# A change to a kernel

A Trainium2 kernel in Tile for eight cores. Each change is traced through the code before it is run; then its result is given, and at the end why.

## The inputs

From the reference program:

~~~python
D_MODEL = 2048
BATCH = 1
SEQ = 256
DEPTH = 2
CHUNK = 64
N_GROUPS = 4
W_G = D_MODEL // N_GROUPS
D_MIX = N_GROUPS * W_G
GMLP_BLOCK = 128
GMLP_HEADS = 4
GMLP_HEAD_DIM = W_G // GMLP_HEADS
MLA_NOPE = 128
MLA_ROPE = 64
MLA_V = 128
MLA_HEADS = W_G // MLA_V
Q_LORA = 3 * D_MODEL // 16
KV_LORA = D_MODEL // 8
ROPE_THETA = 10000.0
Q_BLOCK = 128
SCONV_K = 3
CONF_K = 31
D_FF = 11 * D_MODEL // 4
FFN_K = 3
LN_EPS = 1e-5
RMS_EPS = 1e-6
ALPHA = (2.0 * DEPTH) ** 0.25
BETA = (8.0 * DEPTH) ** -0.25
IN_WIDTHS = (2 * W_G, Q_LORA, KV_LORA, MLA_ROPE, W_G, W_G, W_G, 2 * W_G)
IN_COLS = sum(IN_WIDTHS)
IN_SPLITS = tuple(sum(IN_WIDTHS[:i + 1]) for i in range(len(IN_WIDTHS) - 1))
kernel_name = "hybrid_headgroup_streaming_encoder"
~~~

The reference program's inputs, by name, type and shape, before any split over the cores:

~~~text
x: bfloat16 [1, 256, 2048]
c: bfloat16 [1, 2048]
w_mod: bfloat16 [2, 2048, 12288]
b_mod: bfloat16 [2, 12288]
w_in: bfloat16 [2, 2048, 4288]
gmlp_ln_g: bfloat16 [2, 512]
gmlp_ln_b: bfloat16 [2, 512]
gmlp_w_s: bfloat16 [2, 4, 128, 128]
gmlp_b_s: bfloat16 [2, 4, 128]
mla_q_norm: bfloat16 [2, 384]
mla_w_uq: bfloat16 [2, 384, 768]
mla_kv_norm: bfloat16 [2, 256]
mla_w_ukv: bfloat16 [2, 256, 1024]
sconv_w: bfloat16 [2, 3, 512]
conf_w_dw: bfloat16 [2, 31, 512]
conf_b_dw: bfloat16 [2, 512]
conf_ln_g: bfloat16 [2, 512]
conf_ln_b: bfloat16 [2, 512]
w_out: bfloat16 [2, 2048, 2048]
post_mix_g: bfloat16 [2, 2048]
post_mix_b: bfloat16 [2, 2048]
ffn_w_up: bfloat16 [2, 2048, 11264]
ffn_w_conv: bfloat16 [2, 3, 5632]
ffn_b_conv: bfloat16 [2, 5632]
ffn_w_down: bfloat16 [2, 5632, 2048]
post_ffn_g: bfloat16 [2, 2048]
post_ffn_b: bfloat16 [2, 2048]
~~~

## The kernel

This version passes the check below. Parts that the changes do not touch are left out, as marked.

~~~python
import math
import numpy as np
import concourse.bass as bass
from concourse import mybir
BF = mybir.dt.bfloat16
FH = mybir.dt.float16
F32 = mybir.dt.float32
ALU = mybir.AluOpType
ACT = mybir.ActivationFunctionType
AX = mybir.AxisListType
ALL = ("core_a", "core_b", "hbm")
HEAD = ("core_a", "core_b")
GROUPS = [list(range(8))]
D = 2048
T = 128
NH = 2
DEPTH = 2
ALPHA = (2.0 * DEPTH) ** 0.25
GC = 0.7978845608028654
NEG = -1e30
def input_shard_spec():
    last8 = (None, ALL)
# ... lines 23 to 43 left out
def _tables():
# ... lines 45 to 50 left out
    cs = np.concatenate([cos, cos, -sin, sin], 0)
    rope = np.concatenate([c4, s4, cs], 1).astype(np.float32)
    perm = np.zeros((128, 8, 128), np.float32)
    for m in range(64):
        for dst, src in ((m, m), (64 + m, (m + 32) % 64)):
            perm[96 + src % 8, src // 8, dst] = 1.0
    ident = np.eye(128, dtype=np.float32)
    mask = np.zeros((128, 256), np.float32)
# ... lines 59 to 62 left out
    sel[64:96, 1] = 1.0 / 256
    sel[0:64, 2] = 1.0 / 512
    sel[0, 3] = 0.0
    sel[:, 4] = 1.0
    f32 = np.concatenate([rope, ident], 1)
    b16 = np.concatenate([ident, perm.reshape(128, 1024), mask, sel], 1)
    return f32, b16
class K:
    pass
def kernel(tc, ins, outs):
    nc = tc.nc
    out = outs[0]
    f32np, b16np = _tables()
    tabf_d = nc.inline_tensor(f32np, name="tabf")
    tabb_d = nc.inline_tensor(b16np, name="tabb")
    pid = nc.sync.partition_id()
    V, S, P, PE = nc.vector, nc.scalar, nc.gpsimd, nc.tensor
    import contextlib
    with contextlib.ExitStack() as es:
        cp = es.enter_context(tc.sbuf_pool(name="cp", bufs=1))
        wp = es.enter_context(tc.sbuf_pool(name="wp", bufs=1))
        ap_ = es.enter_context(tc.sbuf_pool(name="ap", bufs=2))
        psb = es.enter_context(tc.psum_pool(name="psb", bufs=4))
        pss = es.enter_context(tc.psum_pool(name="pss", bufs=4))
        def ct(shape, dt, name):
            return cp.tile(shape, dt, name=name)
        def at(shape, dt, tag, bufs=1):
            return ap_.tile(shape, dt, name=tag, tag=tag, bufs=bufs)
        def big(shape=(128, 512), dt=F32):
            return psb.tile(list(shape), dt, name="big", tag="big")
        def small(shape, dt=F32):
            return pss.tile(list(shape), dt, name="small", tag="small")
        S.preload_act_table_set("natural_log_exp_and_others")
        def collect(dst, src, pat, stream, kind="repeat"):
            with tc.collective(
                replica_groups=GROUPS, shared_outs=[dst], sems=1, stream=stream
            ) as cc:
                (rs,) = cc.sems
                inc = cc.remote_dma_broadcast_einops(dst, src, remote_sem=rs, **{kind: pat})
                cc.wait_inc(rs, inc, acquire=[dst])
        wloads = []
        def wdma(o, i):
            ins_ = nc.sync.dma_start(out=o, in_=i)
            if len(wloads) >= 3:
                tc.add_manual_dep(
                    ins_.ins,
                    wloads[-3].ins.name,
                    mybir.DependencyInfo(mybir.DependencyClass.Sync, mybir.DependencyReason.DATA),
                    reason="window",
                )
            wloads.append(ins_)
            return ins_
        cT = ct([128, 16], BF, "cT")
        nc.sync.dma_start(out=cT[:], in_=ins["c"][0].rearrange("(p k) -> p k", k=16))
        xin = ct([128, 2, 256], BF, "xin")
        nc.sync.dma_start(out=xin[:], in_=ins["x"][0].rearrange("(h p) d -> p h d", p=128))
        modw = {}
        def load_mod(l, m):
            v = ins["w_mod"][l].rearrange("(p k) c -> p k c", k=16)
            modw[l, m] = []
            for q in range(2):
                w = wp.tile([128, 8, 256], BF, name="wmod", tag="wmod", bufs=3)
                wdma(w[:], v[:, 8 * q : 8 * q + 8, bass.ds(pid * 256 + m * 2048, 256)])
                modw[l, m].append(w)
        tabb = ct([128, 128 + 1024 + 256 + 8], BF, "tabb")
        P.dma_start(out=tabb[:], in_=tabb_d[:, :])
        tabf = ct([128, 896], F32, "tabf")
        S.dma_start(out=tabf[:], in_=tabf_d[:, :])
        C4, S4, CS = tabf[:, 0:256], tabf[:, 256:512], tabf[:, 512:768]
        identf = tabf[:, 768:896]
        identb = tabb[:, 0:128]
        perm = tabb[:, 128:1152].rearrange("p (r m) -> p r m", r=8)
        mkq, mkk = tabb[:, 1152:1280], tabb[:, 1280:1408]
        selb = tabb[:, 1408:1416]
        load_mod(0, 0)
        load_mod(0, 1)
        vr = ct([20, 256], BF, "vr")
        spid = S.partition_id()
        for l in range(2):
            S.dma_start(
                out=vr[6 * l : 6 * l + 6, :],
                in_=ins["b_mod"][l].rearrange("(m c) -> m c", m=6)[:, bass.ds(spid * 256, 256)],
            )
        for i, nm in enumerate(["post_mix_g", "post_mix_b", "post_ffn_g", "post_ffn_b"]):
            S.dma_start(out=vr[12 + 2 * i : 14 + 2 * i, :], in_=ins[nm][:, :])
        cr = ct([72, 128], BF, "cr")
        V.memset(cr[:], 0.0)
        for l in range(2):
            S.dma_start(out=cr[31 * l : 31 * l + 31, 0:64], in_=ins["conf_w_dw"][l])
            S.dma_start(out=cr[31 * l + 28 : 31 * l + 31, 64:128], in_=ins["sconv_w"][l])
        for i, nm in enumerate(["gmlp_ln_g", "conf_b_dw", "conf_ln_g", "conf_ln_b"]):
            S.dma_start(out=cr[62 + 2 * i : 64 + 2 * i, 0:64], in_=ins[nm][:, :])
        fr = ct([8, 704], BF, "fr")
        for l in range(2):
            S.dma_start(out=fr[3 * l : 3 * l + 3, :], in_=ins["ffn_w_conv"][l])
        S.dma_start(out=fr[6:8, :], in_=ins["ffn_b_conv"][:, :])
        ws_in = ct([128, 2, 128], BF, "ws_in")
        for l in range(2):
            S.dma_start(out=ws_in[:, l, :], in_=ins["gmlp_w_s"][l, 0])
        bsr = ct([128, 2, 128], BF, "bsr")
        V.memset(bsr[:], 0.0)
        S.dma_start(out=bsr[0:1, :, :], in_=ins["gmlp_b_s"][:, 0, :].unsqueeze(0))
        gb_b = ct([128, 2, 64], BF, "gb_b")
        S.dma_start(out=gb_b[:], in_=ins["gmlp_ln_b"][:, :].unsqueeze(0).broadcast_to([128, 2, 64]))
        gn = ct([128, 2, 8], BF, "gn")
        V.memset(gn[:], 0.0)
        for l in range(2):
            S.dma_start(out=gn[0:48, l, :], in_=ins["mla_q_norm"][l].rearrange("(r p) -> p r", p=48))
            S.dma_start(out=gn[64:96, l, :], in_=ins["mla_kv_norm"][l].rearrange("(r p) -> p r", p=32))
        w_in_t, w_o_t, w_q_t, w_k_t = [], [], [], []
        def load_win(l):
            w = wp.tile([128, 16, 552], BF, name="win", tag="win", bufs=1)
            V.memset(w[:, :, 496:512], 0.0)
            v = ins["w_in"][l].rearrange("(k p) c -> p k c", p=128)
            segs = [
                (448, 1024, 48, 48), (512, 1408, 32, 32), (544, 1664, 8, 8),
                (0, 0, 64, 64), (64, 1728, 64, 64), (128, 3776, 64, 64), (192, 2240, 64, 64),
                (256, 3264, 64, 64), (320, 2752, 64, 64), (384, 512, 64, 64),
            ]
            for dst, base, mul, n in segs:
                wdma(w[:, :, dst : dst + n], v[:, :, bass.ds(pid * mul + base, n)])
            w_in_t.append(w)
        def load_mla(l):
            wq = wp.tile([128, 8, 384], FH, name="wq", tag="wq", bufs=1)
            wk = wp.tile([128, 8, 192], FH, name="wk", tag="wk", bufs=1)
            wr = wp.tile([128, 8, 192], BF, name="wr", tag="wr", bufs=1)
            V.memset(wq[:], 0.0)
            V.memset(wk[:], 0.0)
            v = ins["mla_w_uq"][l].rearrange("(r p) c -> p r c", p=48)
            wdma(wr[0:48], v)
            kv = ins["mla_w_ukv"][l].rearrange("(r p) c -> p r c", p=32)
            h = pid // 2
            wdma(wr[64:96, :, 0:128], kv[:, :, bass.ds(h * 256, 128)])
            wdma(wr[64:96, :, 128:192], kv[:, :, bass.ds(h * 128 + pid * 64 + 128, 64)])
            g = gn[0:48, l, :].unsqueeze(2).broadcast_to([48, 8, 192])
            V.tensor_tensor(wq[0:48, :, 0:192], wr[0:48], g, ALU.mult)
            gk = gn[64:96, l, :].unsqueeze(2).broadcast_to([32, 8, 192])
            V.tensor_tensor(wk[64:96, :, :], wr[64:96, :, :], gk, ALU.mult)
            V.tensor_copy(wq[0:48, :, 192:256], wq[0:48, :, 128:192])
            for o in (256, 320):
                V.tensor_copy(wq[0:48, :, o : o + 32], wq[0:48, :, 160:192])
                V.tensor_copy(wq[0:48, :, o + 32 : o + 64], wq[0:48, :, 128:160])
            w_q_t.append(wq)
            w_k_t.append(wk)
        def load_wout(l):
            w = wp.tile([128, 8, 2, 256], BF, name="wo", tag="wo", bufs=1)
            for j, half, grp in ((0, 0, 0), (0, 1, 2), (1, 0, 3), (1, 1, 1)):
                wdma(
                    w[64 * half : 64 * half + 64, :, j, :],
                    ins["w_out"][l, 512 * grp : 512 * grp + 512, :].rearrange("(r p) c -> p r c", p=64),
                )
            w_o_t.append(w)
        def load_up(l):
            v = ins["ffn_w_up"][l].rearrange("(k p) c -> p k c", p=128)
            ch = []
            for q in range(4):
                w = wp.tile([128, 4, 2, 704], BF, name="wup", tag="wup", bufs=4)
                for g in range(2):
                    wdma(w[:, :, g, :], v[:, 4 * q : 4 * q + 4, bass.ds(pid * 704 + g * 5632, 704)])
                ch.append(w)
            return ch
        def combine_up(ch):
            w = wp.tile([128, 16, 2, 64], BF, name="wcomb", tag="wcomb", bufs=1)
            for q in range(4):
                V.tensor_copy(w[:, 4 * q : 4 * q + 4, :, :], ch[q][:, :, :, 640:704])
            return w
        wd_last = ct([128, 2048], BF, "wdl")
        P.memset(wd_last[64:128, :], 0.0)
        def load_down(l):
            v = ins["ffn_w_down"][l]
            ch = []
            for q in range(5):
                w = wp.tile([128, 2048], BF, name="wdn", tag="wdn", bufs=5)
                wdma(w[:], v[128 * q : 128 * q + 128, :])
                ch.append(w)
            wdma(wd_last[0:64, :], v[640:704, :])
            ch.append(wd_last)
            return ch
        def transpose(dst_ps, src, kpart):
            PE.transpose(dst_ps, src, identb[0:kpart, 0:kpart])
        identh = ct([128, 128], FH, "identh")
        V.tensor_copy(identh[:], identb)
        eps_ln = ct([128, 1], F32, "eps_ln")
        V.memset(eps_ln[:], 1e-5)
        eps_rms = ct([128, 1], F32, "eps_rms")
        V.memset(eps_rms[:], 1e-6)
        ones_b = ct([128, 128], BF, "ones_b")
        V.memset(ones_b[:], 1.0)
        vcol = ct([128, 2, 20], F32, "vcol")
        pv = small([128, 2, 32], BF)
        for j in range(2):
            transpose(pv[:, j, 0:20], vr[:, 128 * j : 128 * j + 128], 20)
        V.tensor_copy(vcol[:], pv[:, :, 0:20])
        ccol = ct([128, 72], F32, "ccol")
        pc = small([128, 72], BF)
        transpose(pc[:], cr[0:72, :], 72)
        V.tensor_copy(ccol[:], pc[:])
        ccolb = ct([128, 64], BF, "ccolb")
        V.tensor_copy(ccolb[:], pc[:, 0:64])
        fcol = ct([128, 6, 8], F32, "fcol")
        V.memset(fcol[:], 0.0)
        pf = small([128, 6, 8], BF)
        for i in range(6):
            n = 128 if i < 5 else 64
            transpose(pf[0:n, i, :], fr[:, 128 * i : 128 * i + n], 8)
        V.tensor_copy(fcol[:, 0:5, :], pf[:, 0:5, :])
        V.tensor_copy(fcol[0:64, 5, :], pf[0:64, 5, :])
        ce = ct([128, 16], F32, "ce")
        S.activation(ce[:], cT[:], ACT.Exp, scale=-1.0)
        V.tensor_scalar(ce[:], ce[:], 1.0, None, ALU.add)
        V.reciprocal(ce[:], ce[:])
        V.tensor_tensor(ce[:], cT[:], ce[:], ALU.mult)
        cact = ct([128, 16, 2], BF, "cact")
        V.tensor_copy(cact[:, :, 0], ce[:])
        V.tensor_tensor(cact[:, :, 1], ce[:], cact[:, :, 0], ALU.subtract)
        wsT = ct([128, 2, 128], BF, "wsT")
        pw = small([128, 2, 128], BF)
        for l in range(2):
            transpose(pw[:, l, :], ws_in[:, l, :], 128)
        V.tensor_copy(wsT[:], pw[:])
        V.memset(wsT[64:128, :, 0:64], 0.0)
# ... lines 284 to 287 left out
        for l in range(2):
            pt = small([64, 128])
            PE.matmul(pt[:], gb_b[:, l, :], wsT[:, l, :], start=True, stop=False)
            PE.matmul(pt[:], one0[:], bsr[:, l, :], start=False, stop=True)
            V.tensor_copy(trow[0:64, l, :], pt[:])
        cd = []
        def build_taps(l):
            t_ = wp.tile([128, 31, 128], BF, name="cd", tag="cd", bufs=1)
            V.tensor_tensor(
                t_[:],
                identb.unsqueeze(1).broadcast_to([128, 31, 128]),
                ccolb[:, 31 * l : 31 * l + 31].unsqueeze(2).broadcast_to([128, 31, 128]),
                ALU.mult,
            )
            cd.append(t_)
        build_taps(0)
        wst = {}
        for n, (l, nm) in enumerate([(0, "mix"), (0, "ffn"), (1, "mix"), (1, "ffn")]):
            g = vcol[:, :, 12 + l if nm == "mix" else 16 + l]
            b = vcol[:, :, 14 + l if nm == "mix" else 18 + l]
            t_ = ct([128, 2, 8], BF, f"wst{n}")
            inv = 1.0 / D
            V.memset(t_[:, :, 0:1], inv)
            V.tensor_scalar(t_[:, :, 1], g, inv, None, ALU.mult)
            V.scalar_tensor_tensor(t_[:, :, 2], g, inv, g, ALU.mult, ALU.mult)
            V.scalar_tensor_tensor(t_[:, :, 3], g, inv, b, ALU.mult, ALU.mult)
            V.tensor_scalar(t_[:, :, 4], b, inv, None, ALU.mult)
            V.scalar_tensor_tensor(t_[:, :, 5], b, inv, b, ALU.mult, ALU.mult)
            wst[l, nm] = t_
        xh = [ct([128, 30 + 256], FH, f"xh{l}") for l in range(2)]
        gbuf = [ct([128, 6, 2 + 256], FH, "gb")] * 2
        kT = [ct([128, 256], FH, f"kT{l}") for l in range(2)]
        krT = [ct([128, 256], FH, f"krT{l}") for l in range(2)]
        vT = [ct([128, 2, 128], FH, f"vT{l}") for l in range(2)]
        for l in range(2):
            P.memset(xh[l][:, 0:30], 0.0)
            P.memset(vT[l][:, :, 0:64], 0.0)
        P.memset(gbuf[0][:, :, 0:2], 0.0)
        vn = [ct([128, 128], FH, f"vn{h}") for h in range(2)]
        hid = [ct([128, 6, T], BF, f"hid{h}") for h in range(2)]
        for h in range(2):
# ... lines 329 to 331 left out
        def mod_part(l, ms):
            pm = small([128, len(ms), 2, 2])
            for a, m in enumerate(ms):
                w = modw[l, m]
                for j in range(2):
                    for k in range(16):
                        PE.matmul(
                            pm[:, a, j, :], w[k // 8][:, k % 8, 128 * j : 128 * j + 128], cact[:, k, :],
                            start=(k == 0), stop=(k == 15),
                        )
            for a, m in enumerate(ms):
                t_ = ct([128, 2], F32, f"mod{l}_{m}")
                bias = vcol[:, :, 6 * l + m]
                V.scalar_tensor_tensor(t_[:], pm[:, a, :, 0], 1.0 if m in (1, 2, 4, 5) else 0.0, bias, ALU.add, ALU.add)
                V.tensor_tensor(t_[:], t_[:], pm[:, a, :, 1], ALU.add)
                mod[l, m] = t_
        def rstd(dst, negvar, eps):
            n = dst.shape[1]
            lnv = at([128, n], F32, "lnv", 4)
            S.activation(lnv[:], negvar, ACT.Ln, scale=-1.0, bias=eps)
            S.activation(dst, lnv[:], ACT.Exp, scale=-0.5)
        def bcast_rows(ps, cols):
            for i, c in enumerate(cols):
                PE.matmul(ps[:, i, :], c.broadcast_to([128, 128]), identf, start=True, stop=True)
        hall = [ct([128, 16, T], FH, f"hall{h}") for h in range(2)]
        yall = [ct([128, 16, T], FH, f"yall{h}") for h in range(2)]
        rsum = [yall[h][:].rearrange("p (r j) t -> p r (j t)", j=2) for h in range(2)]
        sall = [ct([128, 8, 12], F32, f"sall{h}") for h in range(2)]
# ... lines 360 to 362 left out
        def norm(h, z, post, pre):
# ... lines 364 to 416 left out
            if post:
# ... lines 418 to 421 left out
                V.tensor_tensor(n[:], z[:], bc(pb, 0), ALU.mult)
                V.tensor_tensor(n[:], n[:], bc(pb, 1), ALU.add)
                x1 = at([128, 2, T], F32, f"x1{h}")
                for j in range(2):
                    V.tensor_scalar(x1[:, j, :], n[:, j, :], post[0][:, j : j + 1], post[1][:, j : j + 1], ALU.mult, ALU.add)
            if not pre:
                return x1
            pb2 = small([128, 2, 128])
            bcast_rows(pb2, list(pre_c))
            bc = lambda p, i: p[:, i : i + 1, :].broadcast_to([128, 2, T])
            m = at([128, 2, T], F32, "m")
            V.tensor_tensor(m[:], x1[:], bc(pb2, 0), ALU.mult)
            V.tensor_tensor(m[:], m[:], bc(pb2, 1), ALU.add)
            hm = at([128, 2, T], FH, f"hm{h}")
            for j in range(2):
                V.tensor_scalar(hm[:, j, :], m[:, j, :], pre[0][:, j : j + 1], pre[1][:, j : j + 1], ALU.mult, ALU.add)
            collect(hall[h][:].rearrange("p (r j) t -> p r (j t)", j=2), hm[:].rearrange("p j t -> p (j t)"), "R p f -> S p R f", f"h{h}")
            a = at([128, 2, T], F32, f"ax{h}")
            S.mul(a[:], x1[:], ALPHA)
            ax[h] = a
            return x1
        def sigm(dst, e):
            V.tensor_scalar(dst, e, 1.0, None, ALU.add)
            V.reciprocal(dst, dst)
        def gelu(src, n, tag, h):
            a = at([128, n], F32, f"ga{tag}{h}")
            b = at([128, n], F32, f"gb{tag}{h}")
            p = src.shape[0]
            A, B = a[0:p, :], b[0:p, :]
            S.activation(A, src, ACT.Square)
            V.tensor_scalar(A, A, 2 * GC * 0.044715, 2 * GC, ALU.mult, ALU.add)
            V.tensor_tensor(A, A, src, ALU.mult)
            S.activation(A, A, ACT.Exp, scale=-1.0)
            sigm(A, A)
            V.tensor_tensor(B, src, A, ALU.mult)
            return B
        def mixers(l, h):
            t0 = T * h
            H, W = hall[h], w_in_t[l]
            def proj(dst, lo, n):
                for k in range(16):
                    PE.matmul(dst, W[:, k, lo : lo + n], H[:, k, :], start=(k == 0), stop=(k == 15))
            pl = big([104, T])
            proj(pl[:], 448, 104)
            lm = at([128, T], FH, f"lm{h}")
            S.copy(lm[0:104, :], pl[:])
            collect(lall[h][0:104], lm[0:104, :], "R p f -> S p R f", f"l{h}")
            m2 = big([128, T])
            proj(m2[:], 128, 128)
            m3 = big([128, T])
            proj(m3[:], 256, 128)
            pvv = small([128, 64])
            for k in range(16):
                PE.matmul(pvv[:], H[:, k, :], W[:, k, 384:448], start=(k == 0), stop=(k == 15))
            m1 = big([128, T])
            proj(m1[:], 0, 128)
            sg = at([128, T], F32, "sg")
            S.activation(sg[0:64, :], m2[0:64, :], ACT.Exp, scale=-1.0)
            S.copy(sg[64:128, :], m2[64:128, :])
            sigm(sg[0:64, :], sg[0:64, :])
            V.tensor_tensor(xh[l][:, 30 + t0 : 30 + t0 + T], sg[:], m3[:], ALU.mult)
            gv = gelu(pvv[:], 64, "v", h)
            cs = at([128, 4], F32, f"cs{h}")
            jk = at([128, 64], F32, "jk")
            S.activation(jk[:], gv, ACT.Copy, scale=1.0 / 512, accum_out=cs[:, 0:1])
            S.activation(jk[:], gv, ACT.Square, scale=512.0**-0.5, accum_out=cs[:, 1:2])
            pcv = small([128, T])
            for k in range(31):
                PE.matmul(pcv[:], cd[l][:, k, :], xh[l][:, t0 + k : t0 + k + T], start=(k == 0), stop=(k == 30))
            Y = at([128, 2, T], FH, f"Y{h}")
            sb = at([128, T], F32, "sb")
            S.copy(sb[64:128, :], m1[64:128, :])
            yd = at([128, T], FH, f"yd{h}")
            S.activation(yd[:], pcv[:], ACT.Identity, bias=ccol[:, 64 + l : 65 + l])
            yq = at([128, T], BF, "yq")
            S.activation(yq[:], yd[:], ACT.Square)
# ... lines 498 to 504 left out
            LA = lall[h]
# ... lines 506 to 519 left out
            wq, wk = w_q_t[l], w_k_t[l]
            def lat(dst, w, lo, n=128):
                for R in range(8):
                    PE.matmul(dst, w[0:104, R, lo : lo + n], LA[0:104, R, :], start=(R == 0), stop=(R == 7))
# ... lines 524 to 572 left out
            V.tensor_tensor(nv[:, 0:2], s2[:, :, 0], s2[:, :, 0], ALU.mult)
            V.tensor_tensor(nv[:, 2:4], nv[:, 0:2], s2[:, :, 1], ALU.subtract)
            rstd(nv[:, 4:6], nv[:, 2:4], eps_ln[:])
            V.scalar_tensor_tensor(nv[:, 6:8], s2[:, :, 0], -1.0, nv[:, 4:6], ALU.mult, ALU.mult)
            V.tensor_scalar(vn[h][:, 0:64], gv, nv[:, 4:5], nv[:, 6:7], ALU.mult, ALU.add)
            pcb = small([128, 2, 128])
            bcast_rows(pcb, [nv[:, 5:6], nv[:, 7:8]])
            pmx = small([128, T])
            PE.matmul(pmx[:], vn[h][:], wsT[:, l, :], start=True, stop=True)
            ya = at([128, T], F32, "ya")
            V.scalar_tensor_tensor(ya[0:64, :], pmx[0:64, :], ccol[0:64, 62 + l : 63 + l], trow[0:64, l, :], ALU.mult, ALU.add)
            V.tensor_tensor(Y[0:64, 0, :], ya[0:64, :], gu, ALU.mult)
            yn = at([128, T], F32, "yn")
            N = yn[0:64, :]
            V.tensor_tensor(N, yd[0:64, :], pcb[0:64, 0, :], ALU.mult)
            V.tensor_tensor(N, N, pcb[0:64, 1, :], ALU.add)
            V.tensor_scalar(N, N, ccol[0:64, 66 + l : 67 + l], ccol[0:64, 68 + l : 69 + l], ALU.mult, ALU.add)
            ye = at([128, T], F32, "ye")
            S.activation(ye[0:64, :], N, ACT.Exp, scale=-1.0)
            sigm(ye[0:64, :], ye[0:64, :])
            V.tensor_tensor(Y[0:64, 1, :], N, ye[0:64, :], ALU.mult)
            collect(yall[h][:].rearrange("p (r j) t -> p r (j t)", j=2), Y[:].rearrange("p j t -> p (j t)"), "R p f -> S p R f", f"h{h}")
        def resid(h, ps, gate):
            z = at([128, 2, T], F32, f"z{h}")
            for j in range(2):
                V.scalar_tensor_tensor(z[:, j, :], ps[:, j, :], gate[:, j : j + 1], ax[h][:, j, :], ALU.mult, ALU.add)
            return z
        def out_proj(l, h):
            W = w_o_t[l]
            ps = big([128, 2, T])
            for j in range(2):
                for k in range(16):
                    PE.matmul(ps[:, j, :], W[:, k // 2, k % 2, 128 * j : 128 * j + 128], yall[h][:, k, :], start=(k == 0), stop=(k == 15))
            return resid(h, ps, mod[l, 2])
        def ffn_up(l, h, W, WC):
            H = hall[h]
            t0 = T * h
            for i in (5, 0, 1, 2, 3, 4):
                if i == 5:
                    pg = big([128, T])
                    for k in range(16):
                        PE.matmul(pg[:], WC[:, k, :, :].rearrange("p g c -> p (g c)"), H[:, k, :], start=(k == 0), stop=(k == 15))
                    n = 64
                    gp, vp = pg[0:64, :], pg[64:128, :]
                else:
                    n = 128
                    pg = big([128, T])
                    for k in range(16):
                        PE.matmul(pg[:], W[k // 4][:, k % 4, 0, 128 * i : 128 * i + 128], H[:, k, :], start=(k == 0), stop=(k == 15))
                    pv_ = big([128, T])
                    for k in range(16):
                        PE.matmul(pv_[:], W[k // 4][:, k % 4, 1, 128 * i : 128 * i + 128], H[:, k, :], start=(k == 0), stop=(k == 15))
                    gp, vp = pg[:], pv_[:]
                G = gbuf[l]
                fc = lambda c: fcol[0:n, i, c : c + 1]
                S.copy(G[0:n, i, 2 + t0 : 2 + t0 + T], gp)
                a = at([128, T], F32, "fa", 2)[0:n, :]
                S.activation(a, gp, ACT.Identity, scale=fc(3 * l + 2), bias=fc(6 + l))
                V.scalar_tensor_tensor(a, G[0:n, i, 1 + t0 : 1 + t0 + T], fc(3 * l + 1), a, ALU.mult, ALU.add)
                V.scalar_tensor_tensor(a, G[0:n, i, t0 : t0 + T], fc(3 * l), a, ALU.mult, ALU.add)
                e = at([128, T], F32, "fe", 2)[0:n, :]
                S.activation(e, a, ACT.Exp, scale=-1.0)
                sigm(e, e)
                V.tensor_tensor(a, a, vp, ALU.mult)
                V.tensor_tensor(hid[h][0:n, i, :], a, e, ALU.mult)
        def ffn_down(l, h, W):
            dm = at([128, 8, 2, T], FH, "dm")
            for b in range(4):
                ps = big([128, 4, T])
                for m in range(4):
                    c0 = 128 * (4 * b + m)
                    for n_, i in enumerate((5, 0, 1, 2, 3, 4)):
                        PE.matmul(ps[:, m, :], W[i][:, c0 : c0 + 128], hid[h][:, i, :], start=(n_ == 0), stop=(n_ == 5))
                dst = dm[:, 2 * b : 2 * b + 2, :, :].rearrange("p s j t -> p (s j) t")
                if b % 2:
                    S.copy(dst, ps[:])
                else:
                    V.tensor_copy(dst, ps[:])
            collect(rsum[h], dm[:].rearrange("p s j t -> p s (j t)"), "R p S f -> S p R f", f"h{h}", "rearrange")
            pz = big([128, 2, T])
            for R in range(8):
                PE.matmul(pz[:].rearrange("p j t -> p (j t)"), identh[:], rsum[h][:, R, :], start=(R == 0), stop=(R == 7))
            return resid(h, pz, mod[l, 5])
        def final(h, x1):
            xb = at([128, 2, T], BF, f"xb{h}")
            V.tensor_copy(xb[:], x1[:])
            po = small([128, 2, 128], BF)
            for j in range(2):
                transpose(po[:, j, :], xb[:, j, :], 128)
            fm = at([128, 256], BF, f"fm{h}")
            V.tensor_copy(fm[:], po[:].rearrange("p j d -> p (j d)"))
            fo = yall[h][:].rearrange("p (r j) t -> p r (j t)", j=2).bitcast(BF)
            collect(fo, fm[:], "R p f -> S p R f", f"h{h}")
            nc.sync.dma_start(out=out[0, T * h : T * h + T, :], in_=yall[h][:].rearrange("p k t -> p (k t)").bitcast(BF))
        load_win(0)
        load_mla(0)
        load_mod(0, 2)
        load_wout(0)
        load_mod(0, 3)
        load_mod(0, 4)
        wup = load_up(0)
        load_mod(0, 5)
        wdn = load_down(0)
        z0 = []
        for h in range(2):
            px = small([128, 2, T], BF)
            for j in range(2):
                transpose(px[:, j, :], xin[:, h, 128 * j : 128 * j + 128], 128)
            z = at([128, 2, T], F32, f"z{h}")
            V.tensor_copy(z[:], px[:])
            z0.append(z)
        mod_part(0, (0, 1))
        for h in range(2):
            norm(h, z0[h], None, (mod[0, 1], mod[0, 0]))
        for l in range(2):
            nxt = None
            for h in range(2):
                mixers(l, h)
            mod_part(l, (2,))
            mod_part(l, (3, 4))
            pg, pb = vcol[:, :, 12 + l], vcol[:, :, 14 + l]
            for h in range(2):
                z = out_proj(l, h)
                norm(h, z, (pg, pb, wst[l, "mix"]), (mod[l, 4], mod[l, 3]))
            mod_part(l, (5,))
            if l == 0:
                load_mod(1, 0)
                load_mod(1, 1)
                load_win(1)
                load_mla(1)
                build_taps(1)
            wcomb = combine_up(wup)
            for h in range(2):
                ffn_up(l, h, wup, wcomb)
            if l == 0:
                mod_part(1, (0, 1))
                load_mod(1, 2)
                load_wout(1)
                load_mod(1, 3)
                load_mod(1, 4)
                nup = load_up(1)
            pg, pb = vcol[:, :, 16 + l], vcol[:, :, 18 + l]
            for h in range(2):
                z = ffn_down(l, h, wdn)
                if l == 0:
                    norm(h, z, (pg, pb, wst[l, "ffn"]), (mod[1, 1], mod[1, 0]))
                else:
                    x1 = norm(h, z, (pg, pb, wst[l, "ffn"]), None)
                    final(h, x1)
            if l == 0:
                load_mod(1, 5)
                wdn = load_down(1)
                wup = nup
~~~

## The check

Each version is built for the chip and then run in the instruction-level simulator with its race detector on. The run must end, and the outputs must be finite and agree with the reference within bounds. A version can fail by a data race, a semaphore race, a deadlock, NaN or inf, wrong values, a read of memory that it has not written, or a refusal by the build. The simulator fills memory that was never written with NaN and refuses most reads of bytes that still belong to an earlier tile. Tile gives a tile its slot at its first write; tiles of one tag take their slots in the order in which the code first writes them, while other ready work may be reordered; a deadlock over slots is found when the kernel is built.

## Change 1, to the kernel above

~~~diff
--- before.py
+++ after.py
@@ -1,4 +1,5 @@
 import math
+import ml_dtypes
 import numpy as np
 import concourse.bass as bass
 from concourse import mybir
@@ -66,7 +67,7 @@
     sel[:, 4] = 1.0
     f32 = np.concatenate([rope, ident], 1)
     b16 = np.concatenate([ident, perm.reshape(128, 1024), mask, sel], 1)
-    return f32, b16
+    return f32, b16.astype(ml_dtypes.bfloat16)
 class K:
     pass
 def kernel(tc, ins, outs):
@@ -119,15 +120,15 @@
         modw = {}
         def load_mod(l, m):
             v = ins["w_mod"][l].rearrange("(p k) c -> p k c", k=16)
-            modw[l, m] = []
+            w = wp.tile([128, 16, 256], BF, name="wup", tag="wup", bufs=5)
             for q in range(2):
-                w = wp.tile([128, 8, 256], BF, name="wmod", tag="wmod", bufs=3)
-                wdma(w[:], v[:, 8 * q : 8 * q + 8, bass.ds(pid * 256 + m * 2048, 256)])
-                modw[l, m].append(w)
+                wdma(w[:, 8 * q : 8 * q + 8, :], v[:, 8 * q : 8 * q + 8, bass.ds(pid * 256 + m * 2048, 256)])
+            modw[l, m] = w
         tabb = ct([128, 128 + 1024 + 256 + 8], BF, "tabb")
-        P.dma_start(out=tabb[:], in_=tabb_d[:, :])
+        S.dma_start(out=tabb[:, 0:128], in_=tabb_d[:, 0:128])
         tabf = ct([128, 896], F32, "tabf")
-        S.dma_start(out=tabf[:], in_=tabf_d[:, :])
+        S.dma_start(out=tabf[:, 768:896], in_=tabf_d[:, 768:896])
+        P.dma_start(out=tabb[:, 128:1416], in_=tabb_d[:, 128:1416])
         C4, S4, CS = tabf[:, 0:256], tabf[:, 256:512], tabf[:, 512:768]
         identf = tabf[:, 768:896]
         identb = tabb[:, 0:128]
@@ -146,33 +147,44 @@
         for i, nm in enumerate(["post_mix_g", "post_mix_b", "post_ffn_g", "post_ffn_b"]):
             S.dma_start(out=vr[12 + 2 * i : 14 + 2 * i, :], in_=ins[nm][:, :])
         cr = ct([72, 128], BF, "cr")
-        V.memset(cr[:], 0.0)
-        for l in range(2):
-            S.dma_start(out=cr[31 * l : 31 * l + 31, 0:64], in_=ins["conf_w_dw"][l])
-            S.dma_start(out=cr[31 * l + 28 : 31 * l + 31, 64:128], in_=ins["sconv_w"][l])
+        P.memset(cr[:], 0.0)
+        for l in range(2):
+            P.dma_start(out=cr[31 * l : 31 * l + 31, 0:64], in_=ins["conf_w_dw"][l])
+            P.dma_start(out=cr[31 * l + 28 : 31 * l + 31, 64:128], in_=ins["sconv_w"][l])
         for i, nm in enumerate(["gmlp_ln_g", "conf_b_dw", "conf_ln_g", "conf_ln_b"]):
-            S.dma_start(out=cr[62 + 2 * i : 64 + 2 * i, 0:64], in_=ins[nm][:, :])
+            P.dma_start(out=cr[62 + 2 * i : 64 + 2 * i, 0:64], in_=ins[nm][:, :])
         fr = ct([8, 704], BF, "fr")
         for l in range(2):
-            S.dma_start(out=fr[3 * l : 3 * l + 3, :], in_=ins["ffn_w_conv"][l])
-        S.dma_start(out=fr[6:8, :], in_=ins["ffn_b_conv"][:, :])
+            P.dma_start(out=fr[3 * l : 3 * l + 3, :], in_=ins["ffn_w_conv"][l])
+        P.dma_start(out=fr[6:8, :], in_=ins["ffn_b_conv"][:, :])
         ws_in = ct([128, 2, 128], BF, "ws_in")
         for l in range(2):
-            S.dma_start(out=ws_in[:, l, :], in_=ins["gmlp_w_s"][l, 0])
+            P.dma_start(out=ws_in[:, l, :], in_=ins["gmlp_w_s"][l, 0])
         bsr = ct([128, 2, 128], BF, "bsr")
-        V.memset(bsr[:], 0.0)
-        S.dma_start(out=bsr[0:1, :, :], in_=ins["gmlp_b_s"][:, 0, :].unsqueeze(0))
+        P.memset(bsr[:], 0.0)
+        P.dma_start(out=bsr[0:1, :, :], in_=ins["gmlp_b_s"][:, 0, :].unsqueeze(0))
         gb_b = ct([128, 2, 64], BF, "gb_b")
-        S.dma_start(out=gb_b[:], in_=ins["gmlp_ln_b"][:, :].unsqueeze(0).broadcast_to([128, 2, 64]))
+        P.dma_start(out=gb_b[:], in_=ins["gmlp_ln_b"][:, :].unsqueeze(0).broadcast_to([128, 2, 64]))
         gn = ct([128, 2, 8], BF, "gn")
-        V.memset(gn[:], 0.0)
-        for l in range(2):
-            S.dma_start(out=gn[0:48, l, :], in_=ins["mla_q_norm"][l].rearrange("(r p) -> p r", p=48))
-            S.dma_start(out=gn[64:96, l, :], in_=ins["mla_kv_norm"][l].rearrange("(r p) -> p r", p=32))
+        P.memset(gn[:], 0.0)
+        for l in range(2):
+            P.dma_start(out=gn[0:48, l, :], in_=ins["mla_q_norm"][l].rearrange("(r p) -> p r", p=48))
+            P.dma_start(out=gn[64:96, l, :], in_=ins["mla_kv_norm"][l].rearrange("(r p) -> p r", p=32))
+        gnf = ct([128, 2, 8], F32, "gnf")
+        P.tensor_copy(gnf[:], gn[:])
+        P.dma_start(out=tabf[:, 0:768], in_=tabf_d[:, 0:768])
         w_in_t, w_o_t, w_q_t, w_k_t = [], [], [], []
+        win_ = ct([128, 16, 552], BF, "win")
+        P.memset(win_[:, :, 496:512], 0.0)
+        wq_ = ct([128, 8, 384], FH, "wq")
+        wk_ = ct([128, 8, 192], FH, "wk")
+        wr_ = ct([128, 8, 192], BF, "wr")
+        cd_ = ct([128, 31, 128], BF, "cd")
+        P.memset(wk_[0:64], 0.0)
+        for R in range(0, 8, 2):
+            P.memset(wq_[:, R : R + 2, :], 0.0)
         def load_win(l):
-            w = wp.tile([128, 16, 552], BF, name="win", tag="win", bufs=1)
-            V.memset(w[:, :, 496:512], 0.0)
+            w = win_
             v = ins["w_in"][l].rearrange("(k p) c -> p k c", p=128)
             segs = [
                 (448, 1024, 48, 48), (512, 1408, 32, 32), (544, 1664, 8, 8),
@@ -183,21 +195,16 @@
                 wdma(w[:, :, dst : dst + n], v[:, :, bass.ds(pid * mul + base, n)])
             w_in_t.append(w)
         def load_mla(l):
-            wq = wp.tile([128, 8, 384], FH, name="wq", tag="wq", bufs=1)
-            wk = wp.tile([128, 8, 192], FH, name="wk", tag="wk", bufs=1)
-            wr = wp.tile([128, 8, 192], BF, name="wr", tag="wr", bufs=1)
-            V.memset(wq[:], 0.0)
-            V.memset(wk[:], 0.0)
+            wq, wk, wr = wq_, wk_, wr_
             v = ins["mla_w_uq"][l].rearrange("(r p) c -> p r c", p=48)
             wdma(wr[0:48], v)
             kv = ins["mla_w_ukv"][l].rearrange("(r p) c -> p r c", p=32)
             h = pid // 2
             wdma(wr[64:96, :, 0:128], kv[:, :, bass.ds(h * 256, 128)])
             wdma(wr[64:96, :, 128:192], kv[:, :, bass.ds(h * 128 + pid * 64 + 128, 64)])
-            g = gn[0:48, l, :].unsqueeze(2).broadcast_to([48, 8, 192])
-            V.tensor_tensor(wq[0:48, :, 0:192], wr[0:48], g, ALU.mult)
-            gk = gn[64:96, l, :].unsqueeze(2).broadcast_to([32, 8, 192])
-            V.tensor_tensor(wk[64:96, :, :], wr[64:96, :, :], gk, ALU.mult)
+            for R in range(8):
+                S.activation(wq[0:48, R, 0:192], wr[0:48, R, :], ACT.Copy, scale=gnf[0:48, l, R : R + 1])
+                S.activation(wk[64:96, R, :], wr[64:96, R, :], ACT.Copy, scale=gnf[64:96, l, R : R + 1])
             V.tensor_copy(wq[0:48, :, 192:256], wq[0:48, :, 128:192])
             for o in (256, 320):
                 V.tensor_copy(wq[0:48, :, o : o + 32], wq[0:48, :, 160:192])
@@ -216,7 +223,7 @@
             v = ins["ffn_w_up"][l].rearrange("(k p) c -> p k c", p=128)
             ch = []
             for q in range(4):
-                w = wp.tile([128, 4, 2, 704], BF, name="wup", tag="wup", bufs=4)
+                w = wp.tile([128, 4, 2, 704], BF, name="wup", tag="wup", bufs=5)
                 for g in range(2):
                     wdma(w[:, :, g, :], v[:, 4 * q : 4 * q + 4, bass.ds(pid * 704 + g * 5632, 704)])
                 ch.append(w)
@@ -248,6 +255,19 @@
         V.memset(eps_rms[:], 1e-6)
         ones_b = ct([128, 128], BF, "ones_b")
         V.memset(ones_b[:], 1.0)
+        one_f = ct([128, 1], F32, "one_f")
+        V.memset(one_f[:], 1.0)
+        def sigm(t):
+            S.activation(t, t, ACT.Exp, scale=-1.0)
+            S.activation(t, t, ACT.Ln, bias=one_f[0 : t.shape[0], :])
+            S.activation(t, t, ACT.Exp, scale=-1.0)
+        ce = ct([128, 16], F32, "ce")
+        V.tensor_scalar(ce[:], cT[:], -40.0, None, ALU.max)
+        sigm(ce[:])
+        V.tensor_tensor(ce[:], cT[:], ce[:], ALU.mult)
+        cact = ct([128, 16, 2], BF, "cact")
+        V.tensor_copy(cact[:, :, 0], ce[:])
+        V.tensor_tensor(cact[:, :, 1], ce[:], cact[:, :, 0], ALU.subtract)
         vcol = ct([128, 2, 20], F32, "vcol")
         pv = small([128, 2, 32], BF)
         for j in range(2):
@@ -257,8 +277,6 @@
         pc = small([128, 72], BF)
         transpose(pc[:], cr[0:72, :], 72)
         V.tensor_copy(ccol[:], pc[:])
-        ccolb = ct([128, 64], BF, "ccolb")
-        V.tensor_copy(ccolb[:], pc[:, 0:64])
         fcol = ct([128, 6, 8], F32, "fcol")
         V.memset(fcol[:], 0.0)
         pf = small([128, 6, 8], BF)
@@ -267,14 +285,6 @@
             transpose(pf[0:n, i, :], fr[:, 128 * i : 128 * i + n], 8)
         V.tensor_copy(fcol[:, 0:5, :], pf[:, 0:5, :])
         V.tensor_copy(fcol[0:64, 5, :], pf[0:64, 5, :])
-        ce = ct([128, 16], F32, "ce")
-        S.activation(ce[:], cT[:], ACT.Exp, scale=-1.0)
-        V.tensor_scalar(ce[:], ce[:], 1.0, None, ALU.add)
-        V.reciprocal(ce[:], ce[:])
-        V.tensor_tensor(ce[:], cT[:], ce[:], ALU.mult)
-        cact = ct([128, 16, 2], BF, "cact")
-        V.tensor_copy(cact[:, :, 0], ce[:])
-        V.tensor_tensor(cact[:, :, 1], ce[:], cact[:, :, 0], ALU.subtract)
         wsT = ct([128, 2, 128], BF, "wsT")
         pw = small([128, 2, 128], BF)
         for l in range(2):
@@ -292,14 +302,9 @@
             V.tensor_copy(trow[0:64, l, :], pt[:])
         cd = []
         def build_taps(l):
-            t_ = wp.tile([128, 31, 128], BF, name="cd", tag="cd", bufs=1)
-            V.tensor_tensor(
-                t_[:],
-                identb.unsqueeze(1).broadcast_to([128, 31, 128]),
-                ccolb[:, 31 * l : 31 * l + 31].unsqueeze(2).broadcast_to([128, 31, 128]),
-                ALU.mult,
-            )
-            cd.append(t_)
+            for k in range(31):
+                S.activation(cd_[:, k, :], identb, ACT.Copy, scale=ccol[:, 31 * l + k : 31 * l + k + 1])
+            cd.append(cd_)
         build_taps(0)
         wst = {}
         for n, (l, nm) in enumerate([(0, "mix"), (0, "ffn"), (1, "mix"), (1, "ffn")]):
@@ -336,7 +341,7 @@
                 for j in range(2):
                     for k in range(16):
                         PE.matmul(
-                            pm[:, a, j, :], w[k // 8][:, k % 8, 128 * j : 128 * j + 128], cact[:, k, :],
+                            pm[:, a, j, :], w[:, k, 128 * j : 128 * j + 128], cact[:, k, :],
                             start=(k == 0), stop=(k == 15),
                         )
             for a, m in enumerate(ms):
@@ -440,9 +445,6 @@
             S.mul(a[:], x1[:], ALPHA)
             ax[h] = a
             return x1
-        def sigm(dst, e):
-            V.tensor_scalar(dst, e, 1.0, None, ALU.add)
-            V.reciprocal(dst, dst)
         def gelu(src, n, tag, h):
             a = at([128, n], F32, f"ga{tag}{h}")
             b = at([128, n], F32, f"gb{tag}{h}")
@@ -451,8 +453,8 @@
             S.activation(A, src, ACT.Square)
             V.tensor_scalar(A, A, 2 * GC * 0.044715, 2 * GC, ALU.mult, ALU.add)
             V.tensor_tensor(A, A, src, ALU.mult)
-            S.activation(A, A, ACT.Exp, scale=-1.0)
-            sigm(A, A)
+            V.tensor_scalar(A, A, -40.0, None, ALU.max)
+            sigm(A)
             V.tensor_tensor(B, src, A, ALU.mult)
             return B
         def mixers(l, h):
@@ -476,9 +478,9 @@
             m1 = big([128, T])
             proj(m1[:], 0, 128)
             sg = at([128, T], F32, "sg")
-            S.activation(sg[0:64, :], m2[0:64, :], ACT.Exp, scale=-1.0)
+            V.tensor_scalar(sg[0:64, :], m2[0:64, :], -40.0, None, ALU.max)
             S.copy(sg[64:128, :], m2[64:128, :])
-            sigm(sg[0:64, :], sg[0:64, :])
+            sigm(sg[0:64, :])
             V.tensor_tensor(xh[l][:, 30 + t0 : 30 + t0 + T], sg[:], m3[:], ALU.mult)
             gv = gelu(pvv[:], 64, "v", h)
             cs = at([128, 4], F32, f"cs{h}")
@@ -588,8 +590,8 @@
             V.tensor_tensor(N, N, pcb[0:64, 1, :], ALU.add)
             V.tensor_scalar(N, N, ccol[0:64, 66 + l : 67 + l], ccol[0:64, 68 + l : 69 + l], ALU.mult, ALU.add)
             ye = at([128, T], F32, "ye")
-            S.activation(ye[0:64, :], N, ACT.Exp, scale=-1.0)
-            sigm(ye[0:64, :], ye[0:64, :])
+            V.tensor_scalar(ye[0:64, :], N, -40.0, None, ALU.max)
+            sigm(ye[0:64, :])
             V.tensor_tensor(Y[0:64, 1, :], N, ye[0:64, :], ALU.mult)
             collect(yall[h][:].rearrange("p (r j) t -> p r (j t)", j=2), Y[:].rearrange("p j t -> p (j t)"), "R p f -> S p R f", f"h{h}")
         def resid(h, ps, gate):
@@ -631,8 +633,8 @@
                 V.scalar_tensor_tensor(a, G[0:n, i, 1 + t0 : 1 + t0 + T], fc(3 * l + 1), a, ALU.mult, ALU.add)
                 V.scalar_tensor_tensor(a, G[0:n, i, t0 : t0 + T], fc(3 * l), a, ALU.mult, ALU.add)
                 e = at([128, T], F32, "fe", 2)[0:n, :]
-                S.activation(e, a, ACT.Exp, scale=-1.0)
-                sigm(e, e)
+                V.tensor_scalar(e, a, -40.0, None, ALU.max)
+                sigm(e)
                 V.tensor_tensor(a, a, vp, ALU.mult)
                 V.tensor_tensor(hid[h][0:n, i, :], a, e, ALU.mult)
         def ffn_down(l, h, W):
@@ -664,14 +666,15 @@
             fo = yall[h][:].rearrange("p (r j) t -> p r (j t)", j=2).bitcast(BF)
             collect(fo, fm[:], "R p f -> S p R f", f"h{h}")
             nc.sync.dma_start(out=out[0, T * h : T * h + T, :], in_=yall[h][:].rearrange("p k t -> p (k t)").bitcast(BF))
-        load_win(0)
-        load_mla(0)
-        load_mod(0, 2)
-        load_wout(0)
-        load_mod(0, 3)
-        load_mod(0, 4)
-        wup = load_up(0)
-        load_mod(0, 5)
+        def load_layer(l):
+            load_win(l)
+            load_mla(l)
+            load_mod(l, 2)
+            load_wout(l)
+            for m in (3, 4, 5):
+                load_mod(l, m)
+            return load_up(l)
+        wup = load_layer(0)
         wdn = load_down(0)
         z0 = []
         for h in range(2):
@@ -681,36 +684,30 @@
             z = at([128, 2, T], F32, f"z{h}")
             V.tensor_copy(z[:], px[:])
             z0.append(z)
-        mod_part(0, (0, 1))
+        mod_part(0, (0,))
+        mod_part(0, (1,))
         for h in range(2):
             norm(h, z0[h], None, (mod[0, 1], mod[0, 0]))
         for l in range(2):
-            nxt = None
-            for h in range(2):
-                mixers(l, h)
+            mixers(l, 0)
             mod_part(l, (2,))
-            mod_part(l, (3, 4))
+            mixers(l, 1)
+            for m in (3, 4, 5):
+                mod_part(l, (m,))
             pg, pb = vcol[:, :, 12 + l], vcol[:, :, 14 + l]
             for h in range(2):
                 z = out_proj(l, h)
                 norm(h, z, (pg, pb, wst[l, "mix"]), (mod[l, 4], mod[l, 3]))
-            mod_part(l, (5,))
-            if l == 0:
-                load_mod(1, 0)
-                load_mod(1, 1)
-                load_win(1)
-                load_mla(1)
-                build_taps(1)
             wcomb = combine_up(wup)
             for h in range(2):
                 ffn_up(l, h, wup, wcomb)
             if l == 0:
-                mod_part(1, (0, 1))
-                load_mod(1, 2)
-                load_wout(1)
-                load_mod(1, 3)
-                load_mod(1, 4)
-                nup = load_up(1)
+                load_mod(1, 0)
+                load_mod(1, 1)
+                mod_part(1, (0,))
+                mod_part(1, (1,))
+                wup = load_layer(1)
+                build_taps(1)
             pg, pb = vcol[:, :, 16 + l], vcol[:, :, 18 + l]
             for h in range(2):
                 z = ffn_down(l, h, wdn)
@@ -720,6 +717,4 @@
                     x1 = norm(h, z, (pg, pb, wst[l, "ffn"]), None)
                     final(h, x1)
             if l == 0:
-                load_mod(1, 5)
                 wdn = load_down(1)
-                wup = nup
~~~

### Trace

1. The hunks, in order.
 - `b16` becomes bfloat16 on the host.
 - `load_mod` uses one [128,16,256] tile in tag `wup`, bufs 5. Tag `wmod` goes.
 - `tabb` and `tabf` load in pieces on S and P.
 - Small loads and memsets move to P. `gnf` is new.
 - `win_`, `wq_`, `wk_`, `wr_`, `cd_` become single `cp` tiles. `wk_` is cleared on rows 0:64, `wq_` on all rows.
 - Norm gains are applied by ScalarE.
 - `load_up` gets bufs 5.
 - `one_f` and a new `sigm` arrive, and `ce`/`cact` move up.
 - `ccolb` goes, and `build_taps` uses `ccol`.
 - `mod_part` indexes `w[:, k, ...]`.
 - Four sigmoid sites gain a clamp at -40.
 - Load order and `mod_part` order change.

2. Table loads. The old P load cast float32 to bf16, which only the GpSimd queue may do. The new `S.dma_start(out=tabb[:, 0:128], ...)` moves bf16 to bf16, so ScalarE may issue it. Columns 0:128 plus 128:1416 cover all 1416. `tabf` 768:896 plus 0:768 covers 896. Closed by the column counts.

3. Slots of tag `wup`. Does the five-slot ring lock up?
 - Layer 0 writes m0, m1, m2, m3, m4, m5, then up0 to up3. The first five fill the slots.
 - m5 needs m0 freed by `mod_part(0, (0,))`, whose matmuls read m0 and `cact`. up0 needs m1. up1 needs m2, freed after `mixers(0, 0)`, whose `win_`, `wq_` and `wk_` loads precede it in program order.
 - up2 and up3 need m3 and m4, freed by their `mod_part` calls after `mixers(0, 1)`. None of these readers needs an up tile.
 - Layer 1: the eleventh tile (mod 1,0) reuses m5, and mod 1,1 to 1,4 reuse up0 to up3 after `ffn_up`. mod 1,5 reuses mod 1,0, already read by `mod_part(1, (0,))`. up0 follows mod 1,1. up1 waits for `mod_part(1, (2,))`, which needs the load of mod 1,2, three places earlier.
 - `mixers(1, 0)` needs the results of `ffn_down(0)`, whose `wdn` tiles are loaded already. No printed cycle.

4. The window in `wdma`. Each load waits for the one three before it. A blocked up1 holds back only later loads: up2, up3 and then `load_down(1)`, whose tiles `ffn_down(1)` reads after `ffn_up(1)`. The edges only point backwards, so by themselves they make no cycle.

5. Space. `wmod` held 3 × 4096 = 12288 bytes per partition. The fifth `wup` slot costs 4·2·704·2 = 11264. `gnf` and `one_f` are small, and `ccolb` goes. The total does not grow materially.

6. Single tiles across layers. `load_win(1)` overwrites `win_` after `mixers(0, 1)` in code order, and Tile tracks the accesses to the columns of `win_` that both touch, so the write waits for the reads. Segments cover 0:448, 448:496, 512:544 and 544:552. Columns 496:512 keep their memset zeros in both layers. The same tracking covers `cd_`, rebuilt by `build_taps(1)`.

7. New sigmoid. For x = -40, exp(40) is about 2e17, ln(1+that) is 40, and exp(-40) is finite. For large x the result is exp(-0) = 1. `one_f` is set before the first `sigm(ce[:])`, and `t.shape[0]` bounds its slice. Where t starts at partition 0 the bias slice matches, and every printed caller starts there. Exp and Ln share the preloaded set; the Trainium skill's page on ScalarE activation LUTs states that `natural_log_exp_and_others` holds both. Closed.

8. Gains. `gn` is zeroed in full and then loaded, and `gnf` copies all of it before `load_mla`. The scale `gnf[64:96, l, R : R + 1]` is one float32 per partition and starts where its input starts. The same page allows a pointer scale. `ccol` holds the same bf16 values widened to float32, so the taps are unchanged.

9. `wq_`. `for R in range(0, 8, 2)` clears pairs 0-1, 2-3, 4-5 and 6-7 over all 128 partitions and 384 columns. Rows 0:48 are then filled. Rows 48:104 remain zero in both layers, since later writes touch only 0:48. Legal and fully written.

10. `wk_`. Who writes each row before it is read?
 - `P.memset(wk_[0:64], 0.0)` writes rows 0 to 63.
 - `S.activation(wk[64:96, R, :], ...)` writes rows 64 to 95 for R = 0 (first), R = 4 (middle) and R = 7 (last), all 192 columns.
 - The removed `V.memset(wk[:], 0.0)` wrote all 128 rows, 96 to 103 among them. No other printed line writes `wk_`.
 - The printed reader is `lat`: `PE.matmul(dst, w[0:104, R, lo : lo + n], LA[0:104, R, :], ...)`. Its contraction takes rows 0 to 103 of whichever `w` it gets.

11. Does `lat` receive `wk`? Its calls lie in lines left out. The printed facts are that `wq, wk = ...` stands directly above a helper parameterised by `w`, and that clearing `wk_[0:64]` matters only to a contraction starting below row 64. `perm` also has a shape that fits `lat`, so the parameter alone does not prove the call. A hidden contraction ending at row 96 would escape.

12. Can rows 96:104 of the other operand mask it? Those `LA` rows carry the eight columns loaded at 544, the rope part, so they are live data; even a zero there would not cancel a NaN weight. `wk_` is its own `cp` tile, so nothing else fills those eight rows. If `lat` gets `wk`, the R = 0 matmul of `mixers(0, 0)` already meets them.

13. Weighing. Slots, space, tables and sigmoid close. The open place is rows 96 to 103 of `wk_`: the full clear is gone and the visible contraction spans 104 rows. That would be met on every schedule, in the first mixer, as a read of bytes never written. The doubt lies only in the hidden calls. The forecast is a failure by unwritten memory.

Verdict before the run: it reads memory that it has not written, or goes out of bounds (chance of passing: 27 in 100).

### Result

The version read memory that it had not written, or went out of bounds.

~~~text
concourse.bass_interp.WorkerFailure: Worker process crashed during simulation: 1 (exit code 1), 2 (exit code 1)
Worker 1 raised RuntimeError: Attempt to read data for sbuf tensor wk_170 (id: 22) accessed memory that's partially uninitialized
(The other workers' errors are in this exception's `raised`, and on stderr.)
~~~

## Trying a fix

Steps 10 and 11 found it: the message's `wk_170` is `wk_`, whose rows 96 to 103 no printed line writes while a 104-row contraction reads them. Workers 1 and 2 crashed. A repair can zero those rows once, beside the existing clear; no other printed tile has the gap.

~~~diff
--- before.py
+++ after.py
@@ -182,4 +182,5 @@
         cd_ = ct([128, 31, 128], BF, "cd")
         P.memset(wk_[0:64], 0.0)
+        P.memset(wk_[96:128], 0.0)
         for R in range(0, 8, 2):
             P.memset(wq_[:, R : R + 2, :], 0.0)
~~~

Rows 0:64, 64:96 and 96:128 now cover all of `wk_`, and the new rows stay zero in both layers, because `load_mla` rewrites only 64:96. No space is added, and the new memset overlaps no other writer. The build had already accepted the slots. A race or a wrong value later in the run could have been hidden by the early crash; the closed steps on slots, window and sigmoid make that less likely. Chance of passing: 85 in 100.

The patched version passed the check.

The passing run confirms that the missing rows of `wk_` were the fault and that the check finds no second one behind it; the patched version was not run on a chip. The one added memset cures it, gives up no part of the change and no overlap that the code shows. That the 104-row contraction of `lat` "reads them" rests on its left-out calls and is likely. No printed line shows another place to mend.

## Why change 1 failed

The rule comes from the check and the code: every byte that a matmul reads must have been written first. Before the change the full clear `V.memset(wk[:], 0.0)` protected these rows.

A chip would likely be harmed too. The matmul would multiply whatever those bytes hold by the `LA` rows 96 to 103, which are gathered from rows 96 to 103 of each core's `lm`, and add it to the sum. Leftover zeros there would hide it.

The trace in hindsight. The forecast was right. Step 10 decided it, by setting the writers of `wk_` against the 104 partitions that `lat` contracts. The sums in step 5 (12288 and 11264 bytes) and the column counts in step 2 hold. Two counts in the trace are off, and neither touches the forecast. Step 3 puts mod 1,2 three places before up1, but in the order of tag `wup` it is five places before, which is why up1 takes its slot with `bufs=5`. Step 1 speaks of four sites that gain a clamp at -40, but the diff adds five, the one on `ce` included.

Step 11 left the calls of `lat` open as left-out lines. The message settles that an instruction reads the unwritten part of `wk_`, but does not name that instruction. Step 12's claim that rows 96:104 are the rope part agrees with the segment `(544, 1664, 8, 8)` and `proj(pl[:], 448, 104)`. The patched version passed, which agrees with the slot walk and the window argument of steps 3 and 4.

To carry over. When a full memset of a padded weight tile is narrowed to partition ranges, add up the ranges of all remaining writers and compare them with the partition range of the matmul that contracts over the tile.
